# Conditioned transformer block: gated convolution, gated linear recurrence, gated feed-forward

A Trainium2 kernel in raw Bass, and a series of changes to it. Each change is traced through the code, then its result is given.

The kernel runs one block of a conditioned network on 1024 tokens of width 1024: a modulated norm, an input projection in four turns with a 31-tap gated convolution and a gated recurrence, an output projection, and a 22-tile gated feed-forward stage. The sync engine streams weight chunks into two `raw` slots, GPSIMD splits each into `w_hi` and `w_lo` in three slots, and the tensor engine multiplies them into the four PSUM pairs. The recurrence runs over eight chunks of 128 tokens, in which the tensor, scalar and vector engines each count finished steps in `at_pe`, `at_act` and `at_dve`, and `after` turns a step name into a count. Each engine has its own queue in one block, and explicit semaphore waits, some wrapped in `Tally` and `apart`, order every shared buffer. SBUF tensors made by `group` give their bytes back when it returns, so buffers of different phases share addresses.

## The inputs

The reference program's inputs, by name, type and shape:

~~~text
x: float32 [1, 1024, 1024]
c: float32 [1, 1024]
w_ada: float32 [1, 1024, 6144]
b_ada: float32 [1, 6144]
g_pre_mix: float32 [1, 1024]
g_post_mix: float32 [1, 1024]
w_in: float32 [1, 1024, 3072]
conv_w: float32 [1, 31, 512]
conv_b: float32 [1, 512]
conv_ln_g: float32 [1, 512]
conv_ln_b: float32 [1, 512]
hgrn_lower_bounds: float32 [1, 512]
hgrn_norm_g: float32 [1, 128]
w_out: float32 [1, 1024, 1024]
g_pre_ffn: float32 [1, 1024]
g_post_ffn: float32 [1, 1024]
w_ffn_in: float32 [1, 1024, 5632]
w_ffn_out: float32 [1, 2816, 1024]
~~~

## The kernel

This version passes the check below. Parts that the changes do not touch are left out, as marked.

~~~python
from contextlib import ExitStack
import concourse.bass as bass
from concourse import mybir
F32 = mybir.dt.float32
F32R = mybir.dt.float32r
BF16 = mybir.dt.bfloat16
I32 = mybir.dt.int32
ALU = mybir.AluOpType
ACT = mybir.ActivationFunctionType
AX_X = mybir.AxisListType.X
ds = bass.ds
P = 128
D = 1024
S = 1024
KT = D // P
TT = S // P
HALF = 512
CHUNK = 64
TAPS = 31
HEADS = 4
CT = 4
FFT = 22
FB = FFT // 2
D_FF = FFT * P
EPS = 1e-6
LEVELS = [64, 32, 16, 8, 4, 2]
RAW = 2
WS = 3
N_IN = 6 * 4
N_OUT = KT
N_FFN = 3 * FFT
N_CHUNKS = N_IN + N_OUT + N_FFN
ROW_C, ROW_GPRE1, ROW_GPOST1, ROW_GPRE2, ROW_GPOST2 = 0, 8, 16, 24, 32
ROW_BADA, ROW_CB, ROW_LNG, ROW_LNB, ROW_LB, ROW_NG, ROWS = 40, 88, 92, 96, 100, 104, 105
AT_DVE = ["DKD", "D0", "KD", "QE", "D1", "XL0", "X0", "D2", "XL1", "X1", "PD", "P0", "D3", "XL2", "X2", "P1",
          "D4", "XL3", "X3", "P2", "D5", "XL4", "X4", "P3", "XL5", "X5", "P4", "ST1", "ST1", "ST1", "ST1", "P5",
          "SS", "ST0", "ST0", "ST0", "ST0", "ON", "MIX", "LO"]
AT_ACT = ["KC", "VC", "EKD", "EB", "EL0", "E0", "EL1", "E1", "EL2", "E2", "KDT", "EL3", "E3", "EL4", "E4",
          "EL5", "E5", "SQ", "LN", "RSTD", "HI"]
AT_PE = ["KDT", "DIAG", "S0", "S1", "S2", "S3", "S4", "S5", "C0", "C1", "O", "OT"]
AT_DVE0 = 2
VEC_LOADS = 12
LN_DVE = 3 * CT
class Tally:
    def __init__(self, eng, sem):
        self.eng, self.sem, self.base, self.turn, self.per, self.n = eng, sem, 0, 0, 0, 0
    def done(self, instruction):
        instruction.then_inc(self.sem, 1)
        self.n += 1
    def wait(self, behind=0):
        self.eng.wait_ge(self.sem, self.base + self.turn * self.per + self.n - behind)
    def last(self):
        return self.sem, self.base + self.turn * self.per + self.n
    def enter(self, turn, per):
        self.base, self.turn, self.per, self.n = self.base + self.n, turn, per, 0
    def leave(self, turns):
        assert self.n == self.per, (self.n, self.per)
        self.base, self.turn, self.per, self.n = self.base + self.per * turns, 0, 0, 0
def build(nc, t_in, out):
# ... lines 60 to 66 left out
    y_spill = nc.dram_tensor("conv_spill", [P, CT, S], F32).ap()
    og_spill = nc.dram_tensor("og_spill", [P, HEADS, S], F32).ap()
    ctx = ExitStack()
    with ctx:
        def sem(name):
            return ctx.enter_context(nc.semaphore(name))
        def group(specs):
            made = []
            with ExitStack() as place:
                for name, shape, dt in specs:
                    made.append(place.enter_context(nc.sbuf_tensor(name, shape, dt)))
            return made
        def keep(name, shape, dt=F32):
            return ctx.enter_context(nc.sbuf_tensor(name, shape, dt))
# ... lines 81 to 115 left out
        q, k, b, v, u, y, ogt, vt, ada, acc = group([
            ("q", [P, HEADS, S], F32), ("k", [P, HEADS, S], F32), ("b", [P, HEADS, S], F32),
            ("v", [P, TT, HEADS * P], F32), ("u", [P, S + TAPS - 1], F32), ("y", [P, S], F32),
            ("ogt", [P, S], F32), ("vt", [P, S], F32), ("ada", [P, 2, D], F32), ("acc", [P, D], F32)])
        _, pmat, state, ogc, mixf, eb = group([
# ... lines 121 to 131 left out
        pair = [ctx.enter_context(nc.psum_tensor(f"pair{i}", [P, S], F32)) for i in range(4)]
        def bank(i):
            return pair[i // 2][:, (i % 2) * HALF:(i % 2 + 1) * HALF]
        consts_ready = sem("consts_ready")
        vec_loaded = sem("vec_loaded")
        vec_turned = sem("vec_turned")
        vec_ready = sem("vec_ready")
# ... lines 139 to 165 left out
        z_log = sem("z_log")
        tap_done = sem("tap_done")
        y_stored = sem("y_stored")
        og_stored = sem("og_stored")
# ... lines 170 to 174 left out
        at_act = sem("at_act")
        at_dve = sem("at_dve")
        at_pe = sem("at_pe")
        ogc_loaded = [sem(f"ogc_loaded{i}") for i in range(2)]
        y4_loaded = sem("y4_loaded")
        ln_pe = sem("ln_pe")
        ln_dve = sem("ln_dve")
        ln_act = sem("ln_act")
        mt_ready = sem("mt_ready")
        ggb_pe = sem("ggb_pe")
        ggb_ready = sem("ggb_ready")
        tail_turned = sem("tail_turned")
        tail_ss = sem("tail_ss")
        tail_done = sem("tail_done")
        x1_ss = sem("x1_ss")
        gate_silu = sem("gate_silu")
        ufull_ready = sem("ufull_ready")
        uhi_ready = sem("uhi_ready")
        u_ready = sem("u_ready")
        down_ready = sem("down_ready")
        y_added = sem("y_added")
        yt_zero = sem("yt_zero")
        out_stored = sem("out_stored")
        def after(order, turn, name, before=0):
            return turn * len(order) + (before + len(order) - order[::-1].index(name))
        passed = sem("passed")
        def apart(eng, *waits):
            for s_, n in waits:
                eng.wait_ge(s_, n)
            eng.sem_inc(passed, 1)
        block = ctx.enter_context(nc.Block())
        @block.sync
        def _(sp):
            a = lambda t, n: t.rearrange("l (r c) -> (l r) c", c=P)
            for row, name, n in ((ROW_C, "c", 8), (ROW_GPRE1, "g_pre_mix", 8), (ROW_GPOST1, "g_post_mix", 8),
                                 (ROW_GPRE2, "g_pre_ffn", 8), (ROW_GPOST2, "g_post_ffn", 8),
                                 (ROW_BADA, "b_ada", 48), (ROW_CB, "conv_b", 4), (ROW_LNG, "conv_ln_g", 4),
                                 (ROW_LNB, "conv_ln_b", 4), (ROW_LB, "hgrn_lower_bounds", 4),
                                 (ROW_NG, "hgrn_norm_g", 1)):
                sp.dma_start(rows_a[row:row + n, :], a(t_in[name], n)).then_inc(vec_loaded, 16)
            sp.dma_start(rows_b[:, :], t_in["conv_w"].rearrange("l j (t c) -> (l j t) c", c=P)).then_inc(vec_loaded, 16)
            for i in range(2):
                sp.dma_start(x0[:, 4 * i:4 * i + 4, :], x_d[:, 4 * i:4 * i + 4, :]).then_inc(x_loaded[i], 16)
            def load(g, src, ready):
                if ready is not None:
                    apart(sp, (w_split, ready))
                sp.dma_start(raw[:, g % RAW, :] if src.shape[1] != KT else
                             raw[:, g % RAW, :].rearrange("p (kt c) -> p kt c", kt=KT), src
                             ).then_inc(raw_loaded[g % RAW], 16)
            def in_tile(base, t):
                return w_in_d[:, :, ds(t * P + base * P, P)]
            def in_round(t, first):
                for j, base in enumerate((4, 0, 12, 8, 20, 16)):
                    load(j, in_tile(base, t), None if first and j < RAW else t * 6 + (j - 1))
            in_round(0, True)
            with sp.Fori(1, 4) as t:
# ... lines 231 to 239 left out
            with sp.Fori(2, TT - 1, 2) as c:
                for par in range(2):
                    apart(sp, (at_dve, after(AT_DVE, c + (par - 2), "MIX", AT_DVE0)))
                    sp.dma_start(ogc[:, par], og_spill[:, :, ds(c * P + par * P, P)]).then_inc(ogc_loaded[par], 16)
            sp.wait_ge(at_dve, after(AT_DVE, TT - 1, "LO", AT_DVE0))
            sp.dma_start(y4[:, :, :], y_spill).then_inc(y4_loaded, 16)
            sp.wait_ge(ln_dve, LN_DVE)
# ... lines 247 to 252 left out
            def ffn_round(bk, last):
                g = G0 + 2
                srcs = [w_up_d[:, :, ds(bk * 2 * P + P, P)], w_up_d[:, :, ds(bk * 2 * P + P + D_FF, P)]]
                if not last:
                    srcs += [w_up_d[:, :, ds(bk * 2 * P + 2 * P, P)], w_up_d[:, :, ds(bk * 2 * P + 2 * P + D_FF, P)]]
                srcs += [w_down_d[:, ds(bk * 2, 1), :], w_down_d[:, ds(bk * 2 + 1, 1), :]]
                for j, src in enumerate(srcs):
                    load(g + j, src, bk * 6 + (g + j - 1))
# ... lines 261 to 266 left out
            sp.wait_ge(out_stored, 16 * TT)
        @block.gpsimd
        def _(pool):
            me = Tally(pool, pool_self)
            me.done(pool.memset(ident[:, :], 0.0))
            pool.memset(ones[:, :], 1.0).then_inc(consts_ready, 1)
            me.done(pool.memset(masks[:, :, :], 1.0))
            me.wait()
            pool.affine_select(out=ident[:, :], in_=ident[:, :], compare_op=ALU.not_equal, fill=1.0, base=0,
                               pattern=[[-1, P]], channel_multiplier=1).then_inc(consts_ready, 1)
            for n, size in enumerate(LEVELS):
                half, blocks = size // 2, P // size
                m = masks[:, n, :].rearrange("s (b h c) -> s b h c", h=2, c=half)
                me.done(pool.memset(m[:, :, 0, :], 0.0))
                right = m[:, :, 1, :]
                me.done(pool.affine_select(out=right, in_=right, compare_op=ALU.is_ge, fill=0.0, base=0,
                                           pattern=[[-size, blocks], [0, half]], channel_multiplier=1))
                me.wait()
                me.done(pool.affine_select(out=right, in_=right, compare_op=ALU.is_ge, fill=0.0, base=half - 1,
                                           pattern=[[size, blocks], [0, half]], channel_multiplier=-1))
            me.wait()
            pool.memset(lb_tmp[:, 4, :], 0.0).then_inc(consts_ready, 1)
            def split(j, loads, free):
                apart(pool, (raw_loaded[j % RAW], loads), *([(w_used, free)] if free is not None else []))
                hi, lo, src = w_hi[:, j % WS, :], w_lo[:, j % WS, :], raw[:, j % RAW, :]
                me.done(pool.tensor_copy(hi, src))
                me.wait()
                pool.tensor_tensor(lo, src, hi, ALU.subtract).then_inc(w_split, 1)
            for j in range(6):
                split(j, 16 * (j // RAW + 1), None if j < WS else j - WS + 1)
            turns = N_CHUNKS // 6 - 1
            with pool.Fori(1, turns + 1) as r:
                me.enter(r + (-1), 6)
                for j in range(6):
                    split(j, r * 16 * (6 // RAW) + 16 * (j // RAW + 1), r * 6 + (j - WS + 1))
            me.leave(turns)
            for j in range(N_CHUNKS % 6):
                g = 6 * (turns + 1) + j
                split(j, 16 * (g // RAW + 1), g - WS + 1)
        @block.scalar
        def _(act):
            me = Tally(act, act_self)
            def root_mean_square(src, junk, col, which, count):
                me.done(act.activation(junk, src, ACT.Square, accum_out=ss[:, which, col:col + 1]))
                me.wait()
                return act.activation(rs[:, which, col:col + 1], ss[:, which, col:col + 1], ACT.Sqrt,
                                      scale=1.0 / count, bias=EPS)
            act.wait_ge(vec_ready, 2)
            act.activation(cond[:, :], vec[:, ROW_C:ROW_C + KT], ACT.Silu).then_inc(cond_ready, 1)
            for kt in range(3):
                act.dma_start(ada0[:, kt, :], w_ada_d[:, kt, 0:2 * D]).then_inc(ada0_loaded[kt], 16)
            act.activation(lb_tmp[:, 1, :], lb_tmp[:, 0, :], ACT.Exp).then_inc(cond_ready, 1)
            act.wait_ge(vec_ready, 3)
            act.activation(log_one_less_lb[:, :], one_less_lb[:, :], ACT.Ln).then_inc(cond_ready, 1)
# ... lines 321 to 326 left out
            def hi_parts(call, full):
                for g in range(16):
                    kt, half = g // 2, g % 2
                    act.wait_ge(full_ready, 16 * call + g + 1)
                    dst = (ha_hi if kt < 4 else hb_hi)[:, kt % 4, half * HALF:(half + 1) * HALF]
                    act.activation(dst, full[:, g % 2, :], ACT.Copy).then_inc(hi_ready, 1)
            hi_parts(0, full0)
            act.wait_ge(h_ready, 16)
            with act.Fori(0, 4) as t:
# ... lines 336 to 339 left out
                act.wait_ge(w_used, t * 6 + 1)
                act.wait_ge(tap_done, t * 2 * TAPS)
                act.activation(u[:, TAPS - 1:], pair[0][:, :], ACT.Sigmoid).then_inc(gate_sig, 1)
                apart(act, (w_used, t * 6 + 3))
                me.done(act.activation(k[:, t, :], pair[0][:, :], ACT.Sigmoid, scale=-1.0))
# ... lines 345 to 359 left out
                act.activation(v[:, :, ds(t * P, P)], pair[2][:, :].rearrange("s (c n) -> s c n", n=P),
                               ACT.Copy).then_inc(v_ready, 1)
                act.wait_ge(tap_done, t * 2 * TAPS + 2 * TAPS)
                act.dma_start(y_spill[:, t, :], y[:, :]).then_inc(y_stored, 16)
            me.leave(4)
            act.wait_ge(at_dve, AT_DVE0)
            act.wait_ge(v_ready, HEADS)
            with act.Fori(0, TT) as c:
                order = []
                def signal(name, i_):
                    i_.then_inc(at_act, 1)
                    order.append(name)
                def dve_done(name):
                    act.wait_ge(at_dve, after(AT_DVE, c, name, AT_DVE0))
                cols = ds(c * P, P)
                signal("KC", act.activation(kc[:, :, :], k[:, :, cols], ACT.Copy))
# ... lines 376 to 379 left out
                for n, size in enumerate(LEVELS):
                    dve_done(f"D{n}")
                    if n == 3:
                        act.wait_ge(at_pe, after(AT_PE, c, "KDT"))
                        signal("KDT", act.activation(kdt[:, :, :], bank(2).rearrange("s (h n) -> s h n", n=P), ACT.Copy))
                    dv, ev = (w[:, n % 2].rearrange("p h (g s c) -> p (h g) s c", s=2, c=size // 2) for w in (dd, ee))
                    signal(f"EL{n}", act.activation(ev[:, :, 0, :], dv[:, :, 0, :], ACT.Exp, scale=-1.0))
                    signal(f"E{n}", act.activation(ev[:, :, 1, :], dv[:, :, 1, :], ACT.Exp))
                act.wait_ge(at_pe, after(AT_PE, c, "O"))
                signal("SQ", act.activation(sq[:, :, :], bank(5).rearrange("s (h n) -> s h n", n=P), ACT.Square))
                dve_done("SS")
                signal("LN", act.activation(rs[:, 2, 0:4], ss[:, 2, 0:4], ACT.Ln, scale=1.0 / P, bias=EPS))
                act.wait_ge(at_act, after(AT_ACT, c, "LN"))
                signal("RSTD", act.activation(rs[:, 2, 4:8], rs[:, 2, 0:4], ACT.Exp, scale=-0.5))
                apart(act, (at_dve, after(AT_DVE, c, "MIX", AT_DVE0)))
# ... lines 395 to 402 left out
            me.done(act.activation(ln_rs[:, :], pair[1][:, :], ACT.Ln, scale=1.0 / (CT * P), bias=EPS))
            me.wait()
            act.activation(ln_rs[:, :], ln_rs[:, :], ACT.Exp, scale=-0.5).then_inc(ln_act, 1)
            for t in range(CT):
# ... lines 407 to 411 left out
            def mix_out(n, j, count):
                apart(act, (w_used, count))
                act.activation(mt[:, n, :], pair[j][:, :], ACT.Copy).then_inc(mt_ready, 1)
# ... lines 415 to 420 left out
            def tail_norm(call, i):
                act.wait_ge(tail_turned, TT * call + i + 1)
                root_mean_square(pair[i % 2][:, :], pair[2][:, :], i, 1, D).then_inc(tail_ss, 1)
            def x1_norm(i):
                act.wait_ge(tail_done, i + 1)
                root_mean_square(x1[:, i, :], pair[2][:, :], i, 3, D).then_inc(x1_ss, 1)
# ... lines 427 to 434 left out
            def silu_gate(e, used):
                act.wait_ge(w_used, used)
                act.wait_ge(ufull_ready, e)
                act.activation(gate[:, :], pair[0][:, :], ACT.Silu).then_inc(gate_silu, 1)
            def u_hi_part(e, slot):
                act.wait_ge(ufull_ready, e + 1)
                act.activation(u_hi[:, slot, :], ufull[:, :], ACT.Copy).then_inc(uhi_ready, 1)
# ... lines 442 to 455 left out
        def _(dve):
            me = Tally(dve, dve_self)
            me.done(dve.memset(scan_keep[:, :], 1.0))
            me.wait()
            me.done(dve.memset(scan_keep[:, 0:S:CHUNK], 0.0))
            dve.wait_ge(vec_turned, 1)
            dve.tensor_copy(vec[:, :], pair[3][:, 0:ROWS]).then_inc(vec_ready, 1)
            me.done(dve.tensor_copy(conv_w_col[:, :], pair[3][:, P:P + TAPS * CT]))
            dve.wait_ge(vec_ready, 1)
            lbv = vec[:, ROW_LB:ROW_LB + HEADS]
            dve.tensor_tensor(lb_tmp[:, 0, :], lbv, lbv, ALU.subtract).then_inc(vec_ready, 1)
            dve.wait_ge(cond_ready, 2)
            me.done(dve.reciprocal(lb_tmp[:, 2, :], lb_tmp[:, 1, :]))
            me.wait()
            me.done(dve.tensor_tensor(lb_tmp[:, 3, :], lb_tmp[:, 1, :], lb_tmp[:, 2, :], ALU.mult))
            me.wait()
            me.done(dve.tensor_tensor(lb_tmp[:, 2, :], lb_tmp[:, 3, :], lb_tmp[:, 3, :], ALU.subtract))
            me.wait()
            dve.tensor_scalar(one_less_lb[:, :], lb_tmp[:, 2, :], -1.0, 1.0, ALU.mult, ALU.add).then_inc(vec_ready, 1)
            def normalise(dst, src, col, which):
                me.done(dve.reciprocal(rs[:, which, col:col + 1], rs[:, which, col:col + 1]))
                me.wait()
                return dve.tensor_scalar(dst, src, rs[:, which, col:col + 1], None, ALU.mult)
            for kt in range(KT):
                dve.wait_ge(ada0_loaded[kt % 3], 16 * (kt // 3 + 1))
                if kt == 0:
                    dve.wait_ge(cond_ready, 1)
                    i_ = dve.tensor_scalar(acc0[:, :], ada0[:, 0, :], cond[:, 0:1], None, ALU.mult)
                else:
                    dve.wait_ge(ada0_used, kt)
                    i_ = dve.scalar_tensor_tensor(out=acc0[:, :], in0=ada0[:, kt % 3, :], scalar=cond[:, kt:kt + 1],
# ... lines 487 to 491 left out
            me.done(dve.tensor_tensor(mod[:, 0:16], pair[3][:, 256:272], vec[:, ROW_BADA:ROW_BADA + 16], ALU.add))
            me.wait()
            dve.scalar_tensor_tensor(out=gs[:, 0, :], in0=mod[:, 8:16], scalar=1.0,
                                     in1=vec[:, ROW_GPRE1:ROW_GPRE1 + KT], op0=ALU.add, op1=ALU.mult).then_inc(mod_ready, 1)
            dve.wait_ge(mod_ready, 1)
            def modulate(call, full, shift):
                def lo(g):
                    kt, half = g // 2, g % 2
                    dve.wait_ge(hi_ready, 16 * call + g + 1)
                    cols = slice(half * HALF, (half + 1) * HALF)
                    hi = (ha_hi if kt < 4 else hb_hi)[:, kt % 4, cols]
                    dve.tensor_tensor((ha_lo if kt < 4 else hb_lo)[:, kt % 4, cols], full[:, g % 2, :], hi,
                                      ALU.subtract).then_inc(h_ready, 1)
                for g in range(16):
                    kt = g // 2
                    dve.wait_ge(turned, 16 * call + g + 1)
                    if g >= 2:
                        dve.wait_ge(h_ready, 16 * call + g - 1)
                    dve.tensor_scalar(full[:, g % 2, :], bank(g % 4), gs[:, call, kt:kt + 1],
                                      mod[:, shift + kt:shift + kt + 1], ALU.mult, ALU.add).then_inc(full_ready, 1)
                    if g:
                        lo(g - 1)
                lo(15)
            modulate(0, full0, 0)
            dve.wait_ge(h_ready, 16)
            me.done(dve.memset(u[:, 0:TAPS - 1], 0.0))
            IN_DVE = 4 + 3
            cwv = conv_w_col[:, :].rearrange("p (j t) -> p j t", t=CT)
            with dve.Fori(0, 4) as t:
                me.enter(t, IN_DVE)
                dve.wait_ge(tap_done, t * 2 * TAPS)
                me.wait()
                me.done(dve.tensor_copy(tile_w[:, :], cwv[:, :, t]))
                me.done(dve.tensor_copy(tile_cols[:, 0:1], vec[:, ds(t + ROW_CB, 1)]))
                me.done(dve.tensor_copy(tile_cols[:, 1:2], one_less_lb[:, ds(t, 1)]))
                me.done(dve.tensor_copy(lb_tmp[:, 0, 0:1], log_one_less_lb[:, ds(t, 1)]))
                for j in range(KT):
                    dve.wait_ge(ada_loaded[j % 2], t * 16 * (KT // 2) + 16 * (j // 2 + 1))
                    if j == 0:
                        i_ = dve.tensor_scalar(acc[:, :], ada[:, 0, :], cond[:, 0:1], None, ALU.mult)
                    else:
                        dve.wait_ge(ada_used, t * KT + j)
                        i_ = dve.scalar_tensor_tensor(out=acc[:, :], in0=ada[:, j % 2, :], scalar=cond[:, j:j + 1],
                                                      in1=acc[:, :], op0=ALU.mult, op1=ALU.add)
                    i_.then_inc(ada_used, 1)
                me.wait()
                dve.wait_ge(gate_sig, t + 1)
                dve.wait_ge(w_used, t * 6 + 2)
                dve.tensor_tensor(u[:, TAPS - 1:], u[:, TAPS - 1:], pair[1][:, :], ALU.mult).then_inc(u_evac, 1)
                dve.wait_ge(u_evac, t + 1)
                dve.wait_ge(y_stored, t * 16)
                def taps(lo, hi):
                    for j in range(lo, hi):
                        for h in range(2):
                            dst = y[:, h * HALF:(h + 1) * HALF]
                            src = u[:, h * HALF + j:h * HALF + j + HALF]
                            if j == 0:
                                i_ = dve.tensor_scalar(dst, src, tile_w[:, 0:1], tile_cols[:, 0:1], ALU.mult, ALU.add)
                            else:
                                dve.wait_ge(tap_done, t * 2 * TAPS + (2 * j + h - 1))
                                i_ = dve.scalar_tensor_tensor(out=dst, in0=src, scalar=tile_w[:, j:j + 1], in1=dst,
                                                              op0=ALU.mult, op1=ALU.add)
                            i_.then_inc(tap_done, 1)
                taps(0, 11)
                dve.wait_ge(z_log, t + 1)
                dve.scalar_tensor_tensor(out=b[:, t, :], in0=pair[0][:, :], scalar=0.0, in1=b[:, t, :],
                                         op0=ALU.min, op1=ALU.subtract).then_inc(z_evac, 1)
                dve.wait_ge(z_evac, t + 1)
                me.done(dve.tensor_scalar(b[:, t, :], b[:, t, :], lb_tmp[:, 0, 0:1], None, ALU.add))
                me.done(dve.tensor_scalar(k[:, t, :], k[:, t, :], tile_cols[:, 1:2], None, ALU.mult))
                me.wait()
                me.done(dve.tensor_tensor_scan(b[:, t, :], scan_keep[:, :], b[:, t, :], 0.0, ALU.mult, ALU.add))
                taps(11, TAPS)
                dve.wait_ge(modt_summed, t + 1)
                dve.tensor_tensor(mod[:, ds(t * KT + 16, KT)], pair[3][:, 288:288 + KT],
                                  vec[:, ds(t * KT + (ROW_BADA + 16), KT)], ALU.add).then_inc(modt_ready, 1)
            me.leave(4)
            dve.wait_ge(modt_ready, 4)
            dve.scalar_tensor_tensor(out=gs[:, 1, :], in0=mod[:, 32:40], scalar=1.0,
                                     in1=vec[:, ROW_GPRE2:ROW_GPRE2 + KT], op0=ALU.add, op1=ALU.mult).then_inc(mod_ready, 1)
            dve.tensor_tensor(gg[:, 0, :], mod[:, 16:24], vec[:, ROW_GPOST1:ROW_GPOST1 + KT], ALU.mult).then_inc(mod_ready, 1)
            dve.tensor_tensor(gg[:, 1, :], mod[:, 40:48], vec[:, ROW_GPOST2:ROW_GPOST2 + KT], ALU.mult).then_inc(mod_ready, 1)
            me.wait()
            dve.wait_ge(w_used, N_IN)
            dve.wait_ge(v_ready, HEADS)
            dve.wait_ge(og_stored, 16 * HEADS)
            dve.wait_ge(y_stored, 16 * CT)
            dve.wait_ge(v_turned, 4)
            dve.wait_ge(consts_ready, 3)
            dve.memset(pmat[:, :, :], 0.0).then_inc(at_dve, 1)
            dve.memset(state[:, :, :, :], 0.0).then_inc(at_dve, 1)
            dve.wait_ge(at_dve, 2)
            with dve.Fori(0, TT // 2) as half_c:
                for par in range(2):
                    c = half_c * 2 + par
                    order = []
                    def emit(name, i_):
                        i_.then_inc(at_dve, 1)
                        order.append(name)
                    def own(name):
                        dve.wait_ge(at_dve, after(AT_DVE, c, name, AT_DVE0))
                    def act_done(name):
                        dve.wait_ge(at_act, after(AT_ACT, c, name))
                    def pe_done(name):
                        dve.wait_ge(at_pe, after(AT_PE, c, name))
                    cols = ds(c * P, P)
                    bch = b[:, :, cols].rearrange("p h (g c) -> p h g c", c=CHUNK)
                    emit("DKD", dve.tensor_tensor(dd[:, 1].rearrange("p h (g c) -> p h g c", c=CHUNK), bch,
                                                  bch[:, :, :, CHUNK - 1:CHUNK].to_broadcast([P, HEADS, 2, CHUNK]), ALU.subtract))
                    def diff(n):
                        size = LEVELS[n]
                        bv = b[:, :, cols].rearrange("p h (g c) -> p h g c", c=size)
                        ref = bv[:, :, :, size // 2 - 1:size // 2].to_broadcast([P, HEADS, P // size, size])
                        emit(f"D{n}", dve.tensor_tensor(dd[:, n % 2].rearrange("p h (g c) -> p h g c", c=size), bv, ref, ALU.subtract))
                    def scaled(n):
                        size = LEVELS[n]
                        act_done(f"E{n}")
                        ev, xv, kv, qv = (w.rearrange("p h (g s c) -> p h g s c", s=2, c=size // 2)
                                          for w in (ee[:, n % 2], xr[:, n % 3], k[:, :, cols], q[:, :, cols]))
                        emit(f"XL{n}", dve.tensor_tensor(xv[:, :, :, 0, :], kv[:, :, :, 0, :], ev[:, :, :, 0, :], ALU.mult))
                        emit(f"X{n}", dve.tensor_tensor(xv[:, :, :, 1, :], qv[:, :, :, 1, :], ev[:, :, :, 1, :], ALU.mult))
                    def place(name, mask, src):
                        emit(name, dve.copy_predicated(pmat[:, :, :],
                                                       mask.bitcast(I32).unsqueeze(1).to_broadcast([P, HEADS, P]),
                                                       src.rearrange("s (h n) -> s h n", n=P)))
                    def level_in(n):
                        apart(dve, (at_pe, after(AT_PE, c, f"S{n}")), (at_dve, after(AT_DVE, c, f"P{n - 1}" if n else "PD", AT_DVE0)))
                        place(f"P{n}", masks[:, n, :], bank((n + 1) % 2))
                    diff(0)
# ... lines 621 to 627 left out
                    scaled(1)
                    apart(dve, (at_pe, after(AT_PE, c, "DIAG")))
                    place("PD", ident[:, :], bank(0))
                    level_in(0)
# ... lines 632 to 671 left out
            def ln_lo(t):
                dve.wait_ge(ln_act, CT + 1 + 2 * (t + 1))
                dve.tensor_tensor(ha_lo[:, t, :], ln_f[:, t % 2, :], ha_hi[:, t, :], ALU.subtract).then_inc(ln_dve, 1)
# ... lines 675 to 679 left out
            def residual(call, i, tmp):
                dve.wait_ge(tail_ss, TT * call + i + 1)
                me.done(dve.reciprocal(rs[:, 1, i:i + 1], rs[:, 1, i:i + 1]))
                me.wait()
                me.done(dve.scalar_tensor_tensor(out=tmp, in0=pair[i % 2][:, :], scalar=rs[:, 1, i:i + 1], in1=ggb[:, :],
                                                 op0=ALU.mult, op1=ALU.mult))
                me.wait()
                dve.tensor_tensor(x1[:, i, :], x1[:, i, :], tmp, ALU.add).then_inc(tail_done, 1)
            def gg_rows(call):
                dve.wait_ge(ggb_pe, call + 1)
                dve.tensor_copy(ggb[:, :], pair[3][:, :]).then_inc(ggb_ready, 1)
                dve.wait_ge(ggb_ready, call + 1)
# ... lines 692 to 705 left out
            def u_full(e, used):
                dve.wait_ge(gate_silu, e + 1)
                dve.wait_ge(w_used, used)
                dve.wait_ge(u_ready, e)
                dve.tensor_tensor(ufull[:, :], gate[:, :], pair[1][:, :], ALU.mult).then_inc(ufull_ready, 1)
            def u_low(e, slot):
                dve.wait_ge(uhi_ready, e + 1)
                dve.tensor_tensor(u_lo[:, slot, :], ufull[:, :], u_hi[:, slot, :], ALU.subtract).then_inc(u_ready, 1)
            def add_down(bk, used):
                for n in range(KT):
                    if n < KT - 1:
                        dve.wait_ge(down_ready, bk * (KT - 1) + (n + 1))
                    else:
                        dve.wait_ge(w_used, used)
                    dve.tensor_tensor(mt[:, n, :], mt[:, n, :], pair[2 + n % 2][:, :], ALU.add).then_inc(y_added, 1)
# ... lines 721 to 736 left out
        def _(pe):
            pe.wait_ge(consts_ready, 2)
            pe.wait_ge(vec_loaded, 16 * VEC_LOADS)
            pe.transpose(pair[3][:, 0:ROWS], rows_a[:, :], ident[0:ROWS, 0:ROWS])
            pe.transpose(pair[3][:, P:P + TAPS * CT], rows_b[:, :], ident[0:TAPS * CT, 0:TAPS * CT]).then_inc(vec_turned, 1)
            def column_sums(src, dst, tiles):
                for n in range(tiles):
                    i_ = pe.matmul(dst[:, n:n + 1], src[:, n * P:(n + 1) * P], ones[:, 0:1], start=True, stop=True)
                return i_
# ... lines 746 to 748 left out
            def turn_tiles(call, src):
                for g in range(16):
                    kt, half = g // 2, g % 2
                    if g >= 4:
                        pe.wait_ge(full_ready, 16 * call + g - 3)
                    for i in range(4):
                        tile = 4 * half + i
                        pe.wait_ge(xs_ready, TT * call + tile + 1)
                        i_ = pe.transpose(bank(g % 4)[:, i * P:(i + 1) * P], src[:, tile, kt * P:(kt + 1) * P], ident[:, :])
                    i_.then_inc(turned, 1)
            turn_tiles(0, x0)
            def split_product(dst, slot, w_cols, x_hi, x_lo, first, last):
                wh, wl = w_hi[:, slot, w_cols], w_lo[:, slot, w_cols]
                steps = [(wh, x_hi), (wh, x_lo), (wl, x_hi)]
                for s_, (w, x) in enumerate(steps):
                    for half in range(2):
                        cols = slice(half * HALF, (half + 1) * HALF)
                        i_ = pe.matmul(dst[:, cols], w, x[:, cols], start=first and s_ == 0, stop=last and s_ == 2)
                return i_
            def project(dst, slot):
                for kt in range(KT):
                    hi, lo = (ha_hi, ha_lo) if kt < 4 else (hb_hi, hb_lo)
                    i_ = split_product(dst, slot, slice(kt * P, (kt + 1) * P), hi[:, kt % 4, :], lo[:, kt % 4, :],
                                       kt == 0, kt == KT - 1)
                return i_
# ... lines 774 to 791 left out
            with pe.Fori(0, TT) as c:
                order = []
                def signal(name, i_):
                    i_.then_inc(at_pe, 1)
                    order.append(name)
                def dve_done(name):
                    pe.wait_ge(at_dve, after(AT_DVE, c, name, AT_DVE0))
                dve_done("KD")
                for h in range(HEADS):
                    i_ = pe.transpose(bank(2)[:, h * P:(h + 1) * P], kd[:, h, :], ident[:, :])
                signal("KDT", i_)
                pe.wait_ge(at_act, after(AT_ACT, c, "KC"))
                for h in range(HEADS):
                    i_ = pe.matmul(bank(0)[:, h * P:(h + 1) * P], kc[:, h, :], q[:, h, ds(c * P, P)], start=True, stop=True)
                signal("DIAG", i_)
                for n in range(len(LEVELS)):
                    dve_done(f"X{n}")
                    if n:
                        dve_done("PD" if n == 1 else f"P{n - 2}")
                    for h in range(HEADS):
                        i_ = pe.matmul(bank((n + 1) % 2)[:, h * P:(h + 1) * P], xr[:, n % 3, h, :], xr[:, n % 3, h, :],
                                       start=True, stop=True)
                    signal(f"S{n}", i_)
                pe.wait_ge(at_act, after(AT_ACT, c, "KDT"))
                for j in range(2):
                    rows = slice(j * CHUNK, (j + 1) * CHUNK)
# ... lines 818 to 830 left out
                    i_ = pe.transpose(bank(6)[:, h * P:(h + 1) * P], on[:, h, :], ident[:, :])
                signal("OT", i_)
                assert order == AT_PE, order
            pe.wait_ge(y4_loaded, 16)
            for t in range(CT):
                for half in range(2):
                    cols = slice(half * HALF, (half + 1) * HALF)
                    i_ = pe.matmul(pair[0][:, cols], ones[:, :], y4[:, t, cols], start=t == 0, stop=t == CT - 1)
            i_.then_inc(ln_pe, 1)
            for t in range(CT):
                pe.wait_ge(ln_act, t + 1)
                for half in range(2):
                    cols = slice(half * HALF, (half + 1) * HALF)
                    i_ = pe.matmul(pair[1][:, cols], ones[:, :], ln_sq[:, t % 2, cols], start=t == 0, stop=t == CT - 1)
                i_.then_inc(ln_pe, 1)
            def gg_rows(call):
                for n in range(KT):
                    i_ = pe.matmul(pair[3][:, n * P:(n + 1) * P], gg[:, call, n:n + 1].to_broadcast([P, P]), ident[:, :],
                                   start=True, stop=True)
                i_.then_inc(ggb_pe, 1)
            pe.wait_ge(mod_ready, 4)
            pe.wait_ge(at_dve, after(AT_DVE, TT - 1, "LO", AT_DVE0))
            gg_rows(0)
            pe.wait_ge(ln_dve, LN_DVE)
            def out_tile(j, need, free, slot):
                pe.wait_ge(w_split, need)
                if free is not None:
                    pe.wait_ge(mt_ready, free)
                project(pair[j], slot).then_inc(w_used, 1)
            pe.wait_ge(ggb_ready, 1)
            for j in range(3):
                out_tile(j, N_IN + j + 1, None, (N_IN + j) % WS)
            for n in range(3, N_OUT):
                out_tile(n % 3, N_IN + n + 1, n - 2, (N_IN + n) % WS)
            def turn_back(call, src):
                for i in range(TT):
                    if i >= 2:
                        pe.wait_ge(tail_done, TT * call + i - 1)
                    for n in range(KT):
                        i_ = pe.transpose(pair[i % 2][:, n * P:(n + 1) * P], src[:, n, i * P:(i + 1) * P], ident[:, :])
                    i_.then_inc(tail_turned, 1)
            pe.wait_ge(mt_ready, N_OUT)
            turn_back(0, mt)
            pe.wait_ge(tail_done, TT)
            turn_tiles(1, xs)
            pe.wait_ge(h_ready, 32)
            F0 = N_IN + N_OUT
            def gate_up(e, need, slot):
                pe.wait_ge(w_split, need + 1)
                pe.wait_ge(gate_silu, e)
                project(pair[0], slot % WS).then_inc(w_used, 1)
                pe.wait_ge(w_split, need + 2)
                pe.wait_ge(ufull_ready, e)
                project(pair[1], (slot + 1) % WS).then_inc(w_used, 1)
            def down(bk, need, slot):
                pe.wait_ge(w_split, need + 2)
                pe.wait_ge(u_ready, bk * 2 + 2)
                for n in range(KT):
                    if n < 2:
                        pe.wait_ge(y_added, bk * KT)
                    else:
                        pe.wait_ge(y_added, bk * KT + (n - 1))
                    for f in range(2):
                        i_ = split_product(pair[2 + n % 2], (slot + f) % WS, slice(n * P, (n + 1) * P), u_hi[:, f, :],
                                           u_lo[:, f, :], f == 0, f == 1)
                    if n < KT - 1:
                        i_.then_inc(down_ready, 1)
                    else:
                        i_.then_inc(w_used, 2)
            gate_up(0, F0, F0)
            with pe.Fori(0, FB - 1) as bk:
                gate_up(bk * 2 + 1, bk * 6 + (F0 + 2), F0 + 2)
                gate_up(bk * 2 + 2, bk * 6 + (F0 + 4), F0 + 4)
                down(bk, bk * 6 + (F0 + 6), F0 + 6)
            gate_up(FFT - 1, 6 * (FB - 1) + F0 + 2, F0 + 2)
            down(FB - 1, 6 * (FB - 1) + F0 + 4, F0 + 4)
            pe.wait_ge(y_added, FB * KT)
            gg_rows(1)
            turn_back(1, mt)
_SHAPES = [("x", (1, S, D)), ("c", (1, D)), ("w_ada", (1, D, 6 * D)), ("b_ada", (1, 6 * D)), ("g_pre_mix", (1, D)),
           ("g_post_mix", (1, D)), ("w_in", (1, D, 3 * D)), ("conv_w", (1, TAPS, CT * P)), ("conv_b", (1, CT * P)),
           ("conv_ln_g", (1, CT * P)), ("conv_ln_b", (1, CT * P)), ("hgrn_lower_bounds", (1, HEADS * P)),
           ("hgrn_norm_g", (1, P)), ("w_out", (1, D, D)), ("g_pre_ffn", (1, D)), ("g_post_ffn", (1, D)),
           ("w_ffn_in", (1, D, 2 * D_FF)), ("w_ffn_out", (1, D_FF, D))]
def kernel(**inputs):
    import numpy as np
    import concourse.bacc as bacc
    from concourse.bass_utils import run_bass_kernel_spmd
    nc = bacc.Bacc("TRN2", target_bir_lowering=False, num_devices=1)
    arrays, t_in = {}, {}
    for name, shape in _SHAPES:
        a = np.ascontiguousarray(inputs[name])
        assert a.shape == shape, (name, a.shape)
        arrays[f"in_{name}"] = a
        t_in[name] = nc.dram_tensor(f"in_{name}", a.shape, mybir.dt.from_np(a.dtype), kind="ExternalInput").ap()
    out = nc.dram_tensor("out", (1, S, D), F32, kind="ExternalOutput").ap()
    build(nc, t_in, out)
    result = run_bass_kernel_spmd(nc, [arrays], core_ids=[0])
    return result.results[0]["out"]
~~~

## The check

Each version is built for the chip and then run in the instruction-level simulator with its race detector on. The run must end, and the outputs must be finite and agree with the reference within bounds. A version can fail by a data race (a PSUM bank conflict among them), a semaphore race, a deadlock, NaN or inf, wrong values, a read of memory that it has not written, or a refusal by the build. The simulator fills memory that was never written with NaN and refuses most reads of bytes that still belong to an earlier tile.

## Change 1, to the kernel above

~~~diff
--- before.py
+++ after.py
@@ -519,8 +519,6 @@
             cwv = conv_w_col[:, :].rearrange("p (j t) -> p j t", t=CT)
             with dve.Fori(0, 4) as t:
                 me.enter(t, IN_DVE)
-                dve.wait_ge(tap_done, t * 2 * TAPS)
-                me.wait()
                 me.done(dve.tensor_copy(tile_w[:, :], cwv[:, :, t]))
                 me.done(dve.tensor_copy(tile_cols[:, 0:1], vec[:, ds(t + ROW_CB, 1)]))
                 me.done(dve.tensor_copy(tile_cols[:, 1:2], one_less_lb[:, ds(t, 1)]))
@@ -849,9 +847,9 @@
                                    start=True, stop=True)
                 i_.then_inc(ggb_pe, 1)
             pe.wait_ge(mod_ready, 4)
-            pe.wait_ge(at_dve, after(AT_DVE, TT - 1, "LO", AT_DVE0))
             gg_rows(0)
             pe.wait_ge(ln_dve, LN_DVE)
+            pe.wait_ge(at_dve, after(AT_DVE, TT - 1, "LO", AT_DVE0))
             def out_tile(j, need, free, slot):
                 pe.wait_ge(w_split, need)
                 if free is not None:
@@ -904,8 +902,8 @@
                 down(bk, bk * 6 + (F0 + 6), F0 + 6)
             gate_up(FFT - 1, 6 * (FB - 1) + F0 + 2, F0 + 2)
             down(FB - 1, 6 * (FB - 1) + F0 + 4, F0 + 4)
+            gg_rows(1)
             pe.wait_ge(y_added, FB * KT)
-            gg_rows(1)
             turn_back(1, mt)
 _SHAPES = [("x", (1, S, D)), ("c", (1, D)), ("w_ada", (1, D, 6 * D)), ("b_ada", (1, 6 * D)), ("g_pre_mix", (1, D)),
            ("g_post_mix", (1, D)), ("w_in", (1, D, 3 * D)), ("conv_w", (1, TAPS, CT * P)), ("conv_b", (1, CT * P)),
~~~

The change removes the `tap_done` wait and `me.wait()` at the top of the vector engine's projection loop, moves the tensor engine's `at_dve` wait below `gg_rows(0)`, and moves its `y_added` wait below `gg_rows(1)`. Two things are to be checked: whether each turn's writes of `tile_w` and `tile_cols` follow the previous turn's reads, and whether all earlier reads of `pair[3]` finish before each `gg_rows` call overwrites it.

A turn has 2 * 31 = 62 taps, each reading a column of `tile_w`. A tap waits with `dve.wait_ge(tap_done, t * 2 * TAPS + (2 * j + h - 1))`; for j = 30, h = 1 that is t * 62 + 60, so the last two taps stay uncounted. `dve.wait_ge(modt_summed, t + 1)` follows, for the modulation sums. Then the next turn's `tensor_copy(tile_w[:, :], cwv[:, :, t])` rewrites column 30, which both taps read; the wait on `y_stored` comes after the copies. The Trainium skill ("VectorE: DVE Perf Modes") says the drain between Vector ops is no data fence. `tile_w` is overwritten without order. `tile_cols` holds: later taps count its column 0 reads, and the `me.wait()` before the scan counts column 1's.

`gg_rows(0)` follows `pe.wait_ge(y4_loaded, 16)`, and the sync engine loads `y4` after waiting for the same `LO` count. Before `gg_rows(1)`, `down` has waited for `y_added` 80 + 6 = 86 of 88, so the last add can still be reading `pair[3]`. That second fault lies after the feed-forward loop, so `tile_w` is met first.

Verdict: it fails with a data race.

Result: the version failed with a data race.

~~~text
RaceCondition: Single-core race (core 0)
WRITE(tile_w) without proper synchronization with prior op READ(tile_w) which is DVE instruction #147, but this WRITE is only synchronized with DVE instructions through #145.
Prior Instruction I-1553 : DVE TensorScalarPtr wait:S[tap_done]>=R[DVE_tmp_1550] out=[dt.float32@y_set+512:[[1024, 128], [1, 512]]] in=[dt.float32@u_set+542:[[1054, 128], [1, 512]], dt.float32@tile_w_set+30:[[31, 128], [1, 1]], dt.float32@y_set+512:[[1024, 128], [1, 512]]] op0=AluOpType.mult reverse0=False op1=AluOpType.add reverse1=False apply_transpose=False is_tensor_scalar_addr=False is_scalar_tensor_tensor=True is_tensor_tensor_scan=False negate_second_output=False  update:S[tap_done]++1
[cut]
~~~

## Change 2, to the kernel above

~~~diff
--- before.py
+++ after.py
@@ -285,7 +285,7 @@
                 me.done(pool.affine_select(out=right, in_=right, compare_op=ALU.is_ge, fill=0.0, base=half - 1,
                                            pattern=[[size, blocks], [0, half]], channel_multiplier=-1))
             me.wait()
-            pool.memset(lb_tmp[:, 4, :], 0.0).then_inc(consts_ready, 1)
+            pool.memset(u[:, 0:TAPS - 1], 0.0).then_inc(consts_ready, 1)
             def split(j, loads, free):
                 apart(pool, (raw_loaded[j % RAW], loads), *([(w_used, free)] if free is not None else []))
                 hi, lo, src = w_hi[:, j % WS, :], w_lo[:, j % WS, :], raw[:, j % RAW, :]
~~~

The change makes the third `consts_ready` increment on the GPSIMD engine come from a memset of `u[:, 0:TAPS - 1]` instead of a memset of `lb_tmp[:, 4, :]`. Two things are to be checked: whether the bytes of those `u` columns hold no live data of another buffer when that memset runs, and whether it is ordered against the vector engine's own memset of the same columns.

`group` enters its tensors under `with ExitStack() as place:` and returns their bytes on exit, so different groups share addresses. `u` comes from such a group. The vector engine first writes it after `modulate(0, full0, 0)` and `dve.wait_ge(h_ready, 16)`. Those sixteen counts are the subtractions that read `full0`; their other operands live on as matmul inputs, so the wait points to `full0` giving up its bytes to `u`.

The new memset carries the third `consts_ready` increment, behind six mask levels. `full0` is written after `dve.wait_ge(turned, 16 * call + g + 1)`. `turned` comes from the tensor engine, which waited `pe.wait_ge(consts_ready, 2)`, one short of the memset, and `dve.wait_ge(consts_ready, 3)` stands after the projection loop. The memset and the first write of `full0` are unordered, and zeros can land on modulated activations.

The vector engine's memset of the same columns waits for `h_ready`, which its own subtractions raise and which does not carry the third increment either. That second unordered pair stands behind `modulate` on the queue, so `full0` is met first.

Verdict: it fails with a data race.

Result: the version failed with a data race.

~~~text
RaceCondition: Single-core race (core 0)
WRITE(full0) without proper synchronization with prior op WRITE(u) which is Pool instruction #28, but this WRITE is only synchronized with Pool instructions through #9.
Prior Instruction I-345 :  PL Memset wait:S[pool_self]>=20 out=[dt.float32@u_set:[[1054, 128], [1, 30]]] mode=Const constant=0  update:S[consts_ready]++1
Current Instruction I-1122 : DVE TensorScalarPtr wait:S[turned]>=1 out=[dt.float32@full0_set:[[1024, 128], [1, 512]]] in=[dt.float32@pair0_set:[[1024, 128], [1, 512]], dt.float32@gs_set:[[16, 128], [1, 1]], dt.float32@mod_set:[[48, 128], [1, 1]]] op0=AluOpType.mult reverse0=False op1=AluOpType.add reverse1=False apply_transpose=False is_tensor_scalar_addr=False is_scalar_tensor_tensor=False is_tensor_tensor_scan=False negate_second_output=False  update:S[full_ready]++1
~~~

## Change 3, to the kernel above

~~~diff
--- before.py
+++ after.py
@@ -197,11 +197,11 @@
         out_stored = sem("out_stored")
         def after(order, turn, name, before=0):
             return turn * len(order) + (before + len(order) - order[::-1].index(name))
-        passed = sem("passed")
         def apart(eng, *waits):
-            for s_, n in waits:
+            counts = [(s_, n if isinstance(n, int) else eng.snap(n)) for s_, n in waits]
+            eng.wait_ge(vec_loaded, 16 * VEC_LOADS)
+            for s_, n in counts:
                 eng.wait_ge(s_, n)
-            eng.sem_inc(passed, 1)
         block = ctx.enter_context(nc.Block())
         @block.sync
         def _(sp):
@@ -577,7 +577,6 @@
             dve.wait_ge(og_stored, 16 * HEADS)
             dve.wait_ge(y_stored, 16 * CT)
             dve.wait_ge(v_turned, 4)
-            dve.wait_ge(consts_ready, 3)
             dve.memset(pmat[:, :, :], 0.0).then_inc(at_dve, 1)
             dve.memset(state[:, :, :, :], 0.0).then_inc(at_dve, 1)
             dve.wait_ge(at_dve, 2)
@@ -849,9 +848,9 @@
                                    start=True, stop=True)
                 i_.then_inc(ggb_pe, 1)
             pe.wait_ge(mod_ready, 4)
-            pe.wait_ge(at_dve, after(AT_DVE, TT - 1, "LO", AT_DVE0))
             gg_rows(0)
             pe.wait_ge(ln_dve, LN_DVE)
+            pe.wait_ge(at_dve, after(AT_DVE, TT - 1, "LO", AT_DVE0))
             def out_tile(j, need, free, slot):
                 pe.wait_ge(w_split, need)
                 if free is not None:
~~~

The change makes `apart` snap its computed counts and wait on `vec_loaded` first instead of incrementing `passed`, drops the vector engine's `consts_ready` wait, and moves the tensor engine's `at_dve` wait below `gg_rows(0)`. Two things are to be checked: whether every `apart` call still waits for the right counts and can always proceed, and whether `masks` and `pair[3]` remain ordered without the waits in their old places.

`apart` still runs `eng.wait_ge(s_, n)` for every pair, on the calling engine and ahead of the guarded instruction. No printed line waits for `passed`. A count such as `r * 6 + (j - WS + 1)` is snapped inside the turn that uses it, so it holds that turn's value. The added wait asks for 16 * 12 = 192. The sync engine issues eleven row loads and the `rows_b` load first, behind no wait, and by the Trainium skill ("DMA: Bandwidth & Descriptors") each finished transfer supplies its full 16. Every call can proceed.

For `masks`, GPSIMD's `me.wait()` ahead of the `lb_tmp` memset needs 2 + 6 * 3 = 20 counts, so all mask writes are complete before its first `split`. `dve.wait_ge(w_used, N_IN)` asks for 24 consumed chunks, each one that `split` published through `w_split`.

For `pair[3]`, the `LO` count of chunk 7 is 7 * 40 + 42 = 322. The sync engine waits for it before loading `y4`, and `pe.wait_ge(y4_loaded, 16)` precedes `gg_rows(0)`. `pe.wait_ge(mod_ready, 4)` covers the modulation reads, which end before `modt_ready` reaches 4. Both buffers stay ordered.

Verdict: it passes the check.

Result: the version passed the check.

## Change 4, to the kernel above

~~~diff
--- before.py
+++ after.py
@@ -577,7 +577,6 @@
             dve.wait_ge(og_stored, 16 * HEADS)
             dve.wait_ge(y_stored, 16 * CT)
             dve.wait_ge(v_turned, 4)
-            dve.wait_ge(consts_ready, 3)
             dve.memset(pmat[:, :, :], 0.0).then_inc(at_dve, 1)
             dve.memset(state[:, :, :, :], 0.0).then_inc(at_dve, 1)
             dve.wait_ge(at_dve, 2)
~~~

The change removes the vector engine's wait for `consts_ready` to reach 3 before it clears `pmat` and `state` and enters the attention loop. Two things are to be checked: whether the GPSIMD engine's last writes of `masks` are ordered before `level_in` reads them through another chain of semaphores, and whether `ident` is likewise ordered before the `PD` placement reads it.

GPSIMD writes `masks` with one whole memset and, per level, one memset and two `affine_select` calls. With the memset of `ident` that makes 2 + 6 * 3 = 20 counts in `pool_self`. The Trainium skill ("GPSIMD Engine Reference") says consecutive Pool instructions are no barrier between its cores; the `me.wait()` ahead of the `lb_tmp` memset supplies one by requiring all 20. Every `split` follows that wait on the queue, so each `w_split` increment carries finished masks. `project` reads the `w_hi` and `w_lo` that `split` published and then raises `w_used`. The vector engine keeps `dve.wait_ge(w_used, N_IN)`, 24 consumed chunks, before clearing `pmat`, so `level_in` reads complete masks.

`ident` is finished by the first `affine_select`, which raises `consts_ready`, as does the memset of `ones`. The tensor engine waits `pe.wait_ge(consts_ready, 2)`, transposes `rows_a` and `rows_b` with `ident`, and raises `vec_turned`. The vector engine passes `dve.wait_ge(vec_turned, 1)` before its first copy into `vec`, long before `place("PD", ident[:, :], bank(0))`. Both reads remain ordered behind their writers.

Verdict: it passes the check.

Result: the version passed the check.
